# A change to a kernel

A Trainium2 kernel in raw Bass. Each change is traced through the code before it is run; then its result is given, and at the end why.

## The inputs

From the reference program:

~~~python
D_MODEL = 1024
BATCH = 1
SEQ = 128
DEPTH = 1
DEC_BATCH = 1
DEC_SEQ = 1024
PAST_LEN = 256
GRID_W = 64
CONV_W = D_MODEL // 2
DN_HEADS = 4
DK = 128
DV = 128
QK_W = DN_HEADS * DK
V_W = DN_HEADS * DV
D_MIX = CONV_W + V_W
D_FF = ((8 * D_MODEL // 3 + 127) // 128) * 128
CHUNK = 64
EPS = 1e-6
IN_COLS = 3 * CONV_W + 2 * QK_W + 2 * V_W + 4 * DN_HEADS
kernel_name = "hybrid_conv_gdn_diffusion_step"
_drawn_inputs = setup_inputs
def setup_inputs(seed: int = 0) -> dict:
    key = jax.random.key(seed)
    ks = jax.random.split(key, 24)
    nrm = lambda k, shape, s: jax.random.normal(k, shape, jnp.float32) * s
    dt = jnp.exp(jax.random.uniform(ks[10], (DEPTH, 2, DN_HEADS), jnp.float32,
                                    np.log(1e-3), np.log(1e-1)))
    return {
        "x_prompt": nrm(ks[0], (BATCH, SEQ, D_MODEL), 1.0),
        "x_sample": nrm(ks[1], (DEC_BATCH, DEC_SEQ, D_MODEL), 1.0),
        "state_deltanet": nrm(ks[2], (DEC_BATCH, DEPTH, 2, DN_HEADS, DK, DV), 0.3),
        "c": nrm(ks[3], (DEC_BATCH, D_MODEL), 1.0),
        "c_ctx": nrm(ks[4], (D_MODEL,), 1.0),
        "w_ada": nrm(ks[5], (DEPTH, D_MODEL, 6 * D_MODEL), 0.5 * D_MODEL ** -0.5),
        "b_ada": nrm(ks[6], (DEPTH, 6 * D_MODEL), 0.02),
        "norm1_w": 1.0 + nrm(ks[7], (DEPTH, D_MODEL), 0.02),
        "w_in": nrm(ks[8], (DEPTH, D_MODEL, IN_COLS), D_MODEL ** -0.5),
        "conv_a_w": nrm(ks[9], (DEPTH, 3, CONV_W), 0.5),
        "qkv_conv_w": nrm(ks[11], (DEPTH, 3, 2 * QK_W + V_W), 0.5),
        "a_log": jnp.log(jax.random.uniform(ks[12], (DEPTH, 2, DN_HEADS), jnp.float32, 1.0, 16.0)),
        "dt_bias": dt + jnp.log(-jnp.expm1(-dt)),
        "o_norm_w": 1.0 + nrm(ks[13], (DEPTH, DV), 0.02),
        "w_out": nrm(ks[14], (DEPTH, D_MIX, D_MODEL), D_MIX ** -0.5),
        "norm2_w": 1.0 + nrm(ks[15], (DEPTH, D_MODEL), 0.02),
        "w_up": nrm(ks[16], (DEPTH, D_MODEL, 2 * D_FF), D_MODEL ** -0.5),
        "ffn_conv_w": nrm(ks[17], (DEPTH, 3, 3, D_FF), 1.0 / 3.0),
        "w_down": nrm(ks[18], (DEPTH, D_FF, D_MODEL), D_FF ** -0.5),
        "final_norm_w": 1.0 + nrm(ks[19], (D_MODEL,), 0.02),
    }
def setup_inputs(seed=0):
    import zlib
    import numpy as np
    out = dict(_drawn_inputs(seed))
    spreads = {}
    factors = {'state_deltanet': 2.838, 'o_norm_w': 22.394, 'norm2_w': 8.0, 'final_norm_w': 8.153}
    for name, (base, spread) in spreads.items():
        noise = np.random.default_rng([zlib.crc32(name.encode()), seed]).standard_normal(out[name].shape)
        drawn = base * np.exp(spread * noise) if base else spread * noise
        out[name] = __import__('jax').numpy.asarray(drawn.astype(out[name].dtype))
    for name, factor in factors.items():
        out[name] = (out[name] * factor).astype(out[name].dtype)
    return out
~~~

## The kernel

This version passes the check below. Parts that the changes do not touch are left out, as marked.

~~~python
import numpy as np
import concourse.bass as bass
from concourse import mybir
from concourse.alu_op_type import AluOpType as ALU
F32 = mybir.dt.float32
F32R = mybir.dt.float32r
I32 = mybir.dt.int32
ACT = mybir.ActivationFunctionType
P = 128
D = 1024
KT = D // P
LAT, CTX = 1024, 128
T = LAT + CTX
TW = 384
# ... lines 15 to 17 left out
H = 4
TT_ = T // P
# ... lines 20 to 28 left out
MATS = ["ident", "ones", "UI", "LI", "US", "LS"]
# ... lines 30 to 49 left out
B_TAIL = B_FFN + 1 + 16 * GROUPS
ORDER = [4, 5, 6, 7, 12, 8, 9, 10, 11, 0, 1, 2, 3]
# ... lines 52 to 57 stand in the diff
    p, f = np.meshgrid(np.arange(P), np.arange(P), indexing="ij")
    m = {"ident": p == f, "ones": p >= 0, "UI": p <= f, "LI": p >= f, "US": p < f, "LS": p > f}
# ... lines 60 to 84 left out
def build(nc, const, preds, xT, s0, wts, y_out, s_out, yc_d, g_d):
# ... lines 86 to 101 left out
    onw = place("onw", [P, 1], F32)
# ... lines 103 to 179 left out
    dl = []
# ... lines 181 to 190 left out
    for d in range(2):
        dl[d]["og"] = put(f"og{d}", [P, H, P])
# ... lines 193 to 203 left out
    oTok = place("oTok", [P, TT_, H, P], F32, blk(28))
# ... lines 205 to 220 left out
    ps = nc.alloc_psum_tensor("ps", [P, 8, 512], F32)
    def ada_bank(m):
        return 5 if m == 1 else 6
    def mat(name):
        k = C_MAT + MATS.index(name) * P
        return cst[:, k:k + P]
    def bank3(side, n):
        return ps[:, 3 * side + n, 0:TW]
# ... lines 229 to 232 left out
    names = ("cst_in mat_in x_in0 x_in1 x_in2 x_in3 s0_in0 s0_in1 st_out0 st_out1 bias_set z_init ffn_init oz "
             "wh_ready wl_ready ada_used modrow_ready modps_ready sc_zero mod_ready tok_ps tok_done tok_out0 tok_out1 ssk_done lnk_ready sc_ready sq_ready "
             "sq_used sq_last st_done rstd_ready u_ready hH_ready hL_ready blk_done side_free0 side_free1 conv_step "
             "conv_done tanh_done qkv_done yc_out0 yc_out1 yc_high yc_low gate_out gate_last abt_ready g_act g_dve g_pe sc_tab q_out grow_out "
             "level_in0 level_in1 level_in2 level_in3 low_in0 low_in1 low_out level_mask level_sum level_exp kk_done level_done lane0 lane1 lane2 lane_free solved "
             "ycA_in ycB_in x2_in0 x2_in1 x2_in2 x2_in3 M1_ps M1_copy M2_ps mixH mixL fc_done gelu_done "
             "pH_ready pL_ready pL_last y_ready dve_step act_step").split()
    loaded = "kv_in q_in gb_in lz_in og_in".split()
    steps = ("r_mask q_decayed o_sq o_scaled gb_exp r_exp ke vnew tt_off tt_low o_ln o_rs o_add "
             "y_val tt_diag tx_diag z_copy state pt vb o_red o_sum o_final ks qs ty ds out trq q_sq q_sum qk fin zz tt21").split()
    s = {n: nc.alloc_semaphore(n) for n in names + steps + [f"{n}_{d}" for n in loaded for d in range(2)]}
    raw_in = [nc.alloc_semaphore(f"raw_in{k}") for k in range(RAW)]
    ada_in = [nc.alloc_semaphore(f"ada_in{k}") for k in range(ARAW)]
    y_sent = [nc.alloc_semaphore(f"y_sent{b}") for b in range(KT)]
    side_free = [s["side_free0"], s["side_free1"]]
    def units(eng, lo, hi, body):
        n = (hi - lo) // 4
        if n > 1:
            with eng.Fori(0, n) as i:
                for u in range(4):
                    body(i * 4 + (lo + u), lo + u, i)
        else:
            n = 0
        for w in range(lo + 4 * n, hi):
# ... lines 257 to 260 left out
    def landed_at(eng, what, d, n):
        eng.wait_ge(s[f"{what}_{d}"], 16 * n)
    def seen(eng, what, d, n):
        if n > 0:
            eng.wait_ge(s[what], 2 * n - 1 + d)
    def done(ins, what):
        ins.then_inc(s[what], 1)
    def tile_of(d, x):
        return x if d == 0 or x == TT_ - 1 else TT_ - 2 - x
    def rows_of(c):
        return slice(CH * c, CH * c + CH)
    def heads(k):
        return ps[:, k, :].rearrange("p (h n) -> p h n", h=H)
# ... lines 274 to 282 left out
    LAST = TT_ - 1
    def kk_bank(t):
        return 7 - t % 2
    def ended(x):
# ... lines 287 to 292 stand in the diff
        return [(d, tile_of(d, x - 2), x - 6) for d in range(2)] if 6 <= x <= LAST + 1 else []
    with nc.Block() as block:
        @block.sync
        def _(sp):
# ... lines 297 to 321 left out
            def x_again(q):
                sp.dma_start(X[:, 2 * q:2 * q + 2, :], xT[:, 2 * q:2 * q + 2, :]).then_inc(s[f"x2_in{q}"], 16)
# ... lines 324 to 341 left out
            for v in range(RAW + 8, U_OUT + 2 + RAW):
# ... lines 343 to 360 left out
                for t in {20: (4,), 21: (5, 6), 22: (7,), 23: (8,)}.get(v, ()):
                    sp.wait_ge(s["level_done"], t - 3)
                    level_load(t)
                for t in {20: (2,), 21: (3, 4), 22: (5, 6), 23: (7,), 24: (8,), 25: (9, 10)}.get(v, ()):
# ... lines 365 to 368 left out
            for k in range(2):
                sp.wait_ge(s[f"tok_out{k}"], 16 * TT_)
# ... lines 371 to 379 stand in the diff
                    b, t = dl[d], tile_of(d, y)
                    seen(sp, "q_decayed", d, y)
                    r = t * 2 * H + d * H
                    sp.dma_start(b["gb"][:], grow_d[r:r + H, 1, :].unsqueeze(0).broadcast_to([P, H, P])
                                 ).then_inc(s[f"gb_in_{d}"], 16)
                for d in range(2):
                    b, t = dl[d], tile_of(d, y)
# ... lines 387 to 389 left out
                for d in range(2):
                    b, t = dl[d], tile_of(d, y)
# ... lines 392 to 394 left out
                for d in range(2):
                    b, t = dl[d], tile_of(d, y)
                    seen(sp, "qk", d, y)
# ... lines 398 to 403 left out
                if y == 0:
                    sp.wait_ge(s["gate_last"], 16)
                    sp.wait_ge(s["gate_out"], 16 * (N_GATE - 1))
                    for d in range(2):
                        og_load(d, tile_of(d, 4), 0)
                    for k in range(2):
# ... lines 410 to 435 stand in the diff
                sp.dma_start(y_out[:, b, :], X[:, b, :]).then_inc(y_sent[b], 16)
            for b in range(KT):
# ... lines 438 to 440 left out
        def delta_pool(pool):
            gp = nc.gpsimd
            def square(d, t, i):
                b = dl[d]
                seen(pool, "o_sum", d, i)
                done(gp.tensor_tensor(b["osq"][:], oTok[:, t], oTok[:, t], ALU.mult), "o_sq")
            def scale(d, t, i):
                b = dl[d]
                seen(pool, "o_rs", d, i + 1)
                done(gp.tensor_tensor(oTok[:, t], oTok[:, t], along(b["rs"][:], P), ALU.mult), "o_scaled")
            for x in range(-1, TT_):
                y = x + 1
                if y < TT_:
                    for d in range(2):
                        b = dl[d]
                        landed_at(pool, "gb_in", d, y + 1)
                        seen(pool, "pt", d, y)
                        tri = cst[:, C_TRI + P * d:C_TRI + P * d + P]
                        done(gp.tensor_tensor(b["R"][:], b["gb"][:], per_head(tri), ALU.add), "r_mask")
                for d, t, i in summed(x):
                    seen(pool, "o_add", d, x)
                    square(d, t, i)
# ... lines 463 to 471 stand in the diff
                    scale(d, t, i)
            seen(pool, "o_add", 0, TT_)
            square(0, LAST, 4)
            scale(0, LAST, 4)
        def delta_act(act):
            A = nc.scalar.activation
            def first_out(d, x):
                seen(act, "out", d, x + 1)
                done(A(oTok[:, tile_of(d, x)], heads(bank_of(d)[2]), ACT.Copy), "o_add")
            def log_mean(d, i):
                b = dl[d]
                seen(act, "o_sum", d, i + 1)
                seen(act, "o_scaled", d, i)
                done(A(b["rs"][:], b["red"][:], ACT.Ln, scale=1.0 / P, bias=biases[:, 1:2]), "o_ln")
            def root(d, i):
                b = dl[d]
                seen(act, "o_ln", d, i + 1)
                done(A(b["rs"][:], b["rs"][:], ACT.Exp, scale=-0.5), "o_rs")
            def key_end(d, y):
                b, t = dl[d], tile_of(d, y)
                landed_at(act, "kv_in", d, y + 1)
# ... lines 493 to 497 left out
                done(last, "ke")
            def new_values(d, x):
                seen(act, "ty", d, x + 1)
                done(A(dl[d]["Y"][:], heads(bank_of(d)[0]), ACT.Copy, scale=(-1.0 if x < LAST else 1.0)), "vnew")
            for x in range(-1, TT_):
                y = x + 1
                if y < TT_:
                    for d in range(2):
                        b, t = dl[d], tile_of(d, y)
                        seen(act, "r_mask", d, y + 1)
# ... lines 508 to 516 stand in the diff
                if y < TT_:
                    key_end(0, y)
                    act.wait_ge(s["M2_ps"], y + 1)
                    act.wait_ge(s["tx_diag"], y + 1)
                    for d in range(2):
# ... lines 522 to 524 left out
                        for c in range(2):
                            r = slice(CH * c + Q * d, CH * c + Q * d + Q)
                            f = slice(CH * c + Q - Q * d, CH * c + 2 * Q - Q * d)
                            A(b["TT"][y % 2][r, :, f], ps[r, 1, o:o + P].rearrange("p (h n) -> p h n", h=H), ACT.Copy,
# ... lines 529 to 531 left out
                        done(A(TX[r, :, f], ps[r, 1, o:o + P].rearrange("p (h n) -> p h n", h=H), ACT.Copy, scale=-1.0),
# ... lines 533 to 535 left out
                for d, t, i in summed(x):
                    log_mean(d, i)
                for d, t, i in summed(x):
                    root(d, i)
                if 0 <= x < LAST // 2:
                    first_out(0, x)
                if y < TT_:
# ... lines 543 to 545 left out
                    A(qsq, heads(bank_of(0)[3]), ACT.Square).then_inc(s["q_sq"], 1)
                if 0 <= x < LAST // 2:
                    first_out(1, x)
                if x == LAST:
                    seen(act, "out", 1, TT_)
                    done(A(oTok[:, LAST], heads(bank_of(0)[2]), ACT.Copy), "o_add")
                if y < TT_:
                    for d in range(2):
                        own, other = rows_of(d), rows_of(1 - d)
                        seen(act, "tt21", d, y + 1)
                        src = ps[own, bank_of(d)[1], 2 * P:4 * P].rearrange("p (h n) -> p h n", h=H)
                        done(A(dl[d]["TT"][y % 2][own, :, other], src, ACT.Copy, scale=-1.0), "tt_low")
            log_mean(0, 4)
            root(0, 4)
        def delta_dve(dve):
            V = nc.vector
            def wanted(d, x):
                b, t = dl[d], tile_of(d, x)
                seen(dve, "ks", d, x + 1)
                seen(dve, "vb", d, x + 1)
                for h in range(H):
                    last = V.scalar_tensor_tensor(b["Y"][:, h, :], heads(bank_of(d)[0])[:, h, :],
                                                  SC[:, t, d, BG + h:BG + h + 1], b["vb"][:, h, :], ALU.mult, ALU.subtract)
                done(last, "y_val")
            def new_state(d, x):
                b, t = dl[d], tile_of(d, x)
                seen(dve, "ds", d, ended(x))
                if x == LAST:
                    done(V.tensor_scalar(b["S"][:], heads(bank_of(d)[0]), 1.0, None, ALU.mult), "state")
                    return
                for h in range(H):
                    last = V.scalar_tensor_tensor(b["S"][:, h, :], b["S"][:, h, :], SC[:, t, d, CD + h:CD + h + 1],
                                                  heads(bank_of(d)[0])[:, h, :], ALU.mult, ALU.add)
                done(last, "state")
            def second_out(d, x):
                t = tile_of(d, x)
                seen(dve, "out", d, x + 1)
                done(V.tensor_tensor(oTok[:, t], oTok[:, t], heads(bank_of(d)[2]), ALU.add), "o_add")
            def sum_squares(d, t, i):
                b = dl[d]
                seen(dve, "o_sq", d, i + 1)
                seen(dve, "o_ln", d, i)
                done(V.tensor_reduce(b["red"][:], b["osq"][:], mybir.AxisListType.X, ALU.add), "o_red")
                seen(dve, "o_red", d, i + 1)
                done(V.scalar_tensor_tensor(b["red"][:], ssq[:, t, :], P * P * EPS, b["red"][:], ALU.mult, ALU.add), "o_sum")
            def finish(d, t, i, k):
# ... lines 592 to 598 stand in the diff
            def middle(y):
                dve.wait_ge(s["M1_ps"], y + 1)
                for c in range(2):
                    r = slice(CH * c, CH * c + Q)
                    src = ps[r, 1, 0:2 * P].rearrange("p (d h n) -> p d h n", d=2, h=H)
                    last = V.tensor_scalar(M1[r], src, 1.0, None, ALU.mult)
                last.then_inc(s["M1_copy"], 1)
            def diagonal(y):
                for d in range(2):
                    b, t = dl[d], tile_of(d, y)
                    inv = (XT, XN)[d][t // 4][:, :, lane_of(t, d)].rearrange("p n h -> p h n")
                    done(V.tensor_tensor(b["TT"][y % 2][:].rearrange("p h (b n) -> p h b n", n=Q),
                                         inv.unsqueeze(2).broadcast_to([P, H, 4, Q]),
                                         d32(4).unsqueeze(1).broadcast_to([P, H, 4, Q]), ALU.mult), "tt_diag")
                for d in range(2):
                    t, own = tile_of(d, y), rows_of(d)
# ... lines 615 to 620 left out
            def values(d, y):
                b, t = dl[d], tile_of(d, y)
                landed_at(dve, "kv_in", d, y + 1)
                seen(dve, "y_val", d, y)
                done(V.tensor_tensor(b["vb"][:], b["kv"][:, H:2 * H, :], along(field_of(t, d, BT), P), ALU.mult), "vb")
            def weights(d, y):
                b = dl[d]
                seen(dve, "qk", d, y + 1)
                seen(dve, "r_exp", d, y + 1)
                done(V.tensor_tensor(b["PT"][y % 2][:], heads(bank_of(d)[3]), b["R"][:], ALU.mult), "pt")
            for x in range(-1, TT_):
                y = x + 1
                scan, pre = x >= 0, y < TT_
                if scan and x < LAST:
                    wanted(0, x)
                if pre:
                    if y == 0:
                        dve.wait_ge(s["solved"], 2)
                    if y == LAST:
                        dve.wait_ge(s["solved"], 3)
                    middle(y)
                if scan and x < LAST:
                    wanted(1, x)
                for d, t, i in closed(x):
# ... lines 645 to 662 stand in the diff
                        src = ps[0:CH, bank_of(d)[1], 0:2 * P].rearrange("p (h n) -> p h n", h=H)
                        done(V.tensor_scalar(dl[d]["LZ"][0:CH], src, 1.0, None, ALU.mult), "z_copy")
                if LAST // 2 <= x < LAST:
                    second_out(0, x)
                if pre:
                    dve.wait_ge(s["q_sq"], y + 1)
                    V.tensor_reduce(ssq[:, tile_of(0, y), :], qsq, mybir.AxisListType.X, ALU.add).then_inc(s["q_sum"], 1)
# ... lines 670 to 676 stand in the diff
            M = nc.tensor.matmul
            def turn(k, src):
                for h in range(H):
                    last = nc.tensor.transpose(ps[:, k, h * P:h * P + P], src(h), mat("ident"))
                return last
            def by_head(k, left, right, start=True, stop=True):
                for h in range(H):
                    last = M(ps[:, k, h * P:h * P + P], left(h), right(h), start=(start if start is not None else h == 0),
                             stop=(stop if stop is not None else h == H - 1))
                return last
            def with_state(d, x):
                b, t = dl[d], tile_of(d, x)
# ... lines 689 to 691 left out
                done(by_head(bank_of(d)[0], lambda h: QKV[:, H + h, t * P:t * P + P], lambda h: b["S"][:, h, :]), "ks")
                seen(pe, "q_decayed", d, x + 1)
                seen(pe, "o_add", d, x)
                done(by_head(bank_of(d)[2], lambda h: b["qd"][:, h, :], lambda h: b["S"][:, h, :], start=None, stop=False), "qs")
            def solve(d, x):
                b = dl[d]
                src = b["Y"] if x < LAST else b["vb"]
                if x < LAST:
# ... lines 700 to 704 left out
                done(by_head(bank_of(d)[0], lambda h: b["TT"][x % 2][:, h, :], lambda h: src[:, h, :]), "ty")
            def to_state(d, x):
# ... lines 707 to 709 left out
                if x != LAST - 1:
                    done(by_head(bank_of(d)[0], lambda h: b["ke"][x % 2][:, h, :], lambda h: b["Y"][:, h, :]), "ds")
            def within(d, x):
                b = dl[d]
                seen(pe, "vnew", d, x + 1)
                seen(pe, "pt", d, x + 1)
                if x == LAST:
                    seen(pe, "o_add", d, x)
                k = bank_of(d if x < LAST else 0)[2]
                done(by_head(k, lambda h: b["PT"][x % 2][:, h, :], lambda h: b["Y"][:, h, :],
                             start=(None if (x, d) == (LAST, 0) else False), stop=(False if (x, d) == (LAST, 0) else None)), "out")
            def final(d, t, i, k):
                seen(pe, "o_final", d, i)
                seen(pe, "o_scaled", d, i + 1)
                done(turn(k, lambda h: oTok[:, t, h, :]), "fin")
# ... lines 725 to 728 left out
            def first_products(y):
# ... lines 730 to 738 left out
                last.then_inc(s["M1_ps"], 1)
            def second_products(y):
                pe.wait_ge(s["M1_copy"], y + 1)
# ... lines 742 to 752 left out
                last.then_inc(s["M2_ps"], 1)
# ... lines 754 to 764 left out
            def fourth_products(y):
                for d in range(2):
                    b = dl[d]
                    seen(pe, "z_copy", d, y + 1)
                    for h in range(H):
# ... lines 770 to 773 left out
                        else:
                            last = M(ps[CH:P, 5, o:o + CH], mid, b["TT"][y % 2][0:CH, h, 0:CH], start=True, stop=True)
                    done(last, "tt21")
            def queries(d, x, y):
                b, t = dl[d], tile_of(d, y)
                landed_at(pe, "q_in", d, y + 1)
                seen(pe, "pt", d, y)
                seen(pe, "o_final", d, x - 5)
                if d == 0:
                    pe.wait_ge(s["q_sq"], y)
                done(by_head(bank_of(d)[3], lambda h: QKV[:, H + h, t * P:t * P + P], lambda h: b["q"][:, h, :]), "qk")
            def query_rows(y):
                seen(pe, "pt", 0, y + 1)
                turn(bank_of(0)[3], lambda h: dl[0]["q"][:, h, :]).then_inc(s["trq"], 1)
            def closing(x):
                for d, t, i in closed(x):
                    seen(pe, "pt", d, min(x + 1, TT_))
                    pe.wait_ge(s["q_sq"], min(x + 1, TT_))
                    final(d, t, i, bank_of(d)[3])
            pe.wait_ge(s["solved"], 2)
            pe.wait_ge(s["level_done"], TT_)
            for x in range(-1, TT_):
                y = x + 1
                scan, pre = x >= 0, y < TT_
                if scan and x < LAST:
                    with_state(0, x)
                closing(x)
                if y == LAST:
# ... lines 802 to 804 left out
                if scan and x < LAST:
                    with_state(1, x)
                if scan:
# ... lines 808 to 813 left out
                if scan:
# ... lines 815 to 818 left out
                if scan:
                    within(0, x)
                if pre:
                    query_rows(y)
                if scan:
# ... lines 824 to 830 stand in the diff
                pool.wait_ge(s["wh_ready"], u + 1)
                nc.gpsimd.tensor_tensor(wL[:, u4 % 2, :], raw[:, u4 % RAW, :],
# ... lines 833 to 849 left out
            for j in range(4):
                for k in range(3):
# ... lines 852 to 856 left out
                    for t in LEVEL_TILES.get(w + 2, ()):
                        level_sum(t)
            for g in range(N_GATE):
                w = U_GATE + g
                low(w + 2, w + 2)
                if g < N_GATE - 1:
                    pool.wait_ge(side_free[w % 2], w // 2 + 1)
                    pool.dma_start(g_d[:, g, :], acc[:]).then_inc(s["gate_out"], 16)
            delta_pool(pool)
            units(pool, U_OUT + 2, U_FFN + 2, lambda u, u4, i: low(u, u4))
            def p_low(f, slot, cnt):
                pool.wait_ge(s["pH_ready"], cnt)
                nc.gpsimd.tensor_tensor(pL[:, slot, :], fa[:, f % 2, :], pH[:, slot, :].bitcast(F32),
# ... lines 870 to 885 left out
        def _(act):
# ... lines 887 to 893 left out
            def ada_rows(m):
# ... lines 895 to 897 left out
                A(modrow[:, m % 2, :], ps[:, ada_bank(m), :], ACT.Copy).then_inc(s["modrow_ready"], 1)
# ... lines 899 to 914 left out
            def norm_rstd(k, rs, side):
# ... lines 916 to 920 left out
                A(rs[:], rs[:], ACT.Exp, scale=-0.5).then_inc(s["rstd_ready"], 1)
# ... lines 922 to 951 left out
            def token_major(n):
                if n == 0:
                    act.wait_ge(s["abt_ready"], 1)
                    act.wait_ge(s["modps_ready"], 6)
                act.wait_ge(s["tok_ps"], n + 1)
                if n >= 2:
                    act.wait_ge(s[f"tok_out{n % 2}"], 16 * (n // 2))
                copied = A(stage[n % 2][:], heads(6), ACT.Copy)
                if n < TT_:
                    if n >= 2:
                        act.wait_ge(s["ssk_done"], n - 1)
                    copied = A(sqst[n % 2][:], heads(6), ACT.Square)
                copied.then_inc(s["tok_done"], 1)
# ... lines 965 to 973 stand in the diff
                high(b + 2, b + 2, 0)
                if b == U_AB:
# ... lines 976 to 980 left out
                if p:
                    act.wait_ge(s["conv_done"], p)
# ... lines 983 to 997 stand in the diff
                A(gA[:], ab[:, :, 0:8], ACT.Exp, scale=-1.0).then_inc(s["g_act"], 1)
                act.wait_ge(s["g_dve"], 2)
                A(gL[:], gL[:], ACT.Exp, scale=-1.0)
                A(gC[:], gC[:], ACT.Exp, scale=-1.0).then_inc(s["g_act"], 1)
# ... lines 1002 to 1004 left out
                A(cst[:, C_ALOG:C_ALOG + 8], cst[:, C_ALOG:C_ALOG + 8], ACT.Exp).then_inc(s["g_act"], 1)
            def table_sums():
                act.wait_ge(s["g_pe"], 1)
                def gp(k):
                    return ps[:, 7, 72 * k:72 * k + 72].rearrange("p (t d h) -> p t d h", d=2, h=H)
                A(GT[:, 1, :], ps[:, 7, 0:72], ACT.Copy)
                A(gB[:].rearrange("p t c -> p (t c)"), ps[:, 7, 72:144], ACT.Copy)
                A(SC[:, :, :, CD:CD + 4], gp(2), ACT.Exp).then_inc(s["g_act"], 1)
# ... lines 1013 to 1015 left out
            def table_fields():
                act.wait_ge(s["sc_tab"], 1)
                v4 = lambda t: t.rearrange("p t (d h) -> p t d h", d=2)
                A(SC[:, :, :, KE:KE + 4], v4(gB[:]), ACT.Exp)
                A(SC[:, :, 0, BG:BG + 4], la[:, :, 0:H], ACT.Exp)
                A(SC[:, :, 1, BG:BG + 4], GT[:, 0, :].rearrange("p (t c) -> p t c", c=2 * H)[:, :, H:2 * H],
                  ACT.Exp).then_inc(s["g_act"], 1)
            def table_rows():
                act.wait_ge(s["g_pe"], 2)
                A(grow[:].rearrange("p k n -> p (k n)"), ps[0:TT_ * 8, 7, 0:2 * P], ACT.Copy).then_inc(s["g_act"], 1)
            def level_exp(t):
                r = gbA[t % 4]
                act.wait_ge(s["level_sum"], t + 1)
                A(r[:], r[:], ACT.Exp)
                A(gbL[t % 2][CH:P], gbL[t % 2][CH:P], ACT.Exp).then_inc(s["level_exp"], 1)
            for b in range(U_CONV):
# ... lines 1032 to 1040 stand in the diff
                for k in range(3):
                    b = U_CONV + 3 * j + k
                    act.wait_ge(s["blk_done"], b + 1)
                    high(b + 2, b + 2, 0)
                    if k == 0:
                        if j:
                            act.wait_ge(s["yc_out1"], 16 * j)
                        for n in range(NT):
                            last = A(ccb[:, n * TW:n * TW + TW], bank3(b % 2, n), ACT.Copy)
# ... lines 1050 to 1057 stand in the diff
                        if j:
                            act.wait_ge(s["yc_out0"], 16 * j)
                        A(ycH[:], ccb[:], ACT.Copy).then_inc(s["yc_high"], 1)
# ... lines 1061 to 1073 left out
            act.dma_start(g_d[:, N_GATE - 1, :], acc[:]).then_inc(s["gate_last"], 16)
            act.wait_ge(s["gate_last"], 16)
            delta_act(act)
            seen(act, "o_final", 0, 5)
            seen(act, "o_final", 1, 4)
            for h in range(H):
                A(oH[:, h, :].rearrange("p (t n) -> p t n", n=P), oTok[:, :, h, :], ACT.Copy).then_inc(s["mixH"], 1)
# ... lines 1081 to 1089 left out
            def gt_block(f, side):
                if not isinstance(f, int) or f:
                    act.wait_ge(s["fc_done"], f)
                evac_rows(side, gs, gc, 1).then_inc(side_free[side], 1)
            def gelu(f, f4):
                act.wait_ge(s["fc_done"], f + 1)
                A(fa[:, f4 % 2, :], fa[:, f4 % 2, :], ACT.Gelu_apprx_tanh).then_inc(s["gelu_done"], 1)
            def p_high(f, f4, slot, side, nfree):
                act.wait_ge(side_free[side], nfree)
                A(pH[:, slot, :], fa[:, f4 % 2, :], ACT.Copy).then_inc(s["pH_ready"], 1)
# ... lines 1100 to 1134 left out
        def _(dve):
# ... lines 1136 to 1142 left out
            V.tensor_scalar(onw[:], cst[:, C_ON:C_ON + 1], 0.5, None, ALU.mult).then_inc(s["oz"], 1)
# ... lines 1144 to 1150 left out
            def add_bias(lo, hi, n):
                dve.wait_ge(s["modps_ready"], hi)
# ... lines 1153 to 1197 left out
            def conv3(chain, w, done):
# ... lines 1199 to 1207 left out
                last.then_inc(done, 1)
# ... lines 1209 to 1222 left out
            def table_alpha():
                ab = ps[:, 7, 288:432].rearrange("p (t c) -> p t c", c=16)
# ... lines 1225 to 1255 left out
            for b in range(U_CONV):
                if b == U_TOK:
# ... lines 1258 to 1260 left out
                if b % 2 and b < 8:
                    m = 2 + b // 2
                    add_bias(m, m + 1, m + 1 if m < 5 else m + 2)
                    if m == 4:
# ... lines 1265 to 1274 stand in the diff
                dve.wait_ge(s["kk_done"], t + 1)
                dve.wait_ge(s["level_exp"], t + 1)
                if t == 0:
                    dve.wait_ge(s["tok_ps"], 2 * TT_)
                if t == LAST:
# ... lines 1280 to 1283 left out
                for q in range(4):
                    r = slice(Q * q, Q * q + Q)
                    def of_both(lo):
                        return heads(kk_bank(t))[r, :, lo:lo + Q].unsqueeze(1).broadcast_to([Q, 2, H, Q])
                    def decay(lo):
                        return gbA[t % 4][r, :, lo:lo + Q].rearrange("p (d h) n -> p d h n", d=2)
# ... lines 1290 to 1296 left out
                V.tensor_tensor(gbL[t % 2][0:CH].rearrange("p (d h) n -> p d h n", d=2),
                                heads(kk_bank(t))[CH:P, :, 0:CH].unsqueeze(1).broadcast_to([CH, 2, H, CH]),
# ... lines 1299 to 1391 left out
            for h in range(H):
                dve.wait_ge(s["mixH"], h + 1)
                V.tensor_tensor(oL[:, h, :].rearrange("p (t n) -> p t n", n=P), oTok[:, :, h, :],
                                oH[:, h, :].bitcast(F32).rearrange("p (t n) -> p t n", n=P),
                                ALU.subtract).then_inc(s["mixL"], 1)
            def residual(b, side, ob, gate):
                xs = (lambda lo, hi: X[:, ob, lo:hi])
                for n in range(NT):
                    lo, hi = n * TW, min((n + 1) * TW, LAT)
# ... lines 1401 to 1419 left out
            def conv9(f, f4, side, nfree, beside=None):
# ... lines 1421 to 1426 left out
                for dy in range(3):
                    for dx in range(3):
# ... lines 1429 to 1438 left out
                        if (dy, dx) == (2, 2):
                            last.then_inc(s["fc_done"], 1)
# ... lines 1441 to 1445 left out
            def product(f, f4, side, ndone):
                dve.wait_ge(s["gelu_done"], f + 1)
# ... lines 1448 to 1499 left out
        def _(pe):
# ... lines 1501 to 1587 left out
            for u in range(2, U_TOK):
                model_block(u, u, (u % 2, u // 2), lambda k, u=u: ada_in_window(u, k))
            def token_major(n):
                half, t = divmod(n, TT_)
                if n:
                    pe.wait_ge(s["tok_done"], n)
                else:
                    pe.wait_ge(s["modrow_ready"], 6)
                pe.wait_ge(s["qkv_done"], 2 * H if half else H)
                for h in range(H):
                    last = nc.tensor.transpose(ps[:, 6, h * P:h * P + P], QKV[:, (0 if half else H) + h, t * P:t * P + P],
                                               mat("ident"))
                last.then_inc(s["tok_ps"], 1)
            def table_turn():
                pe.wait_ge(side_free[U_AB % 2], U_AB // 2 + 1)
                pe.wait_ge(s["mod_ready"], 7)
                for t in range(TT_):
                    last = M(ps[:, 7, 288 + 16 * t:304 + 16 * t], abT[:, t * P:t * P + P], mat("ident")[0:16, 0:16],
                             start=True, stop=True)
                last.then_inc(s["abt_ready"], 1)
            def table_sums():
                pe.wait_ge(s["g_dve"], 4)
                for d in range(2):
                    for k, m in enumerate((("UI", "LS"), ("LI", "US"))[d]):
                        M(ps[:, 7, 72 * k:72 * k + 72].rearrange("p (t c) -> p t c", c=8)[:, :, 4 * d:4 * d + 4],
                          mat(m), la[:, :, 4 * d:4 * d + 4], start=True, stop=True)
                M(ps[:, 7, 144:216], mat("ones"), la[:].rearrange("p t c -> p (t c)"), start=True,
                  stop=True).then_inc(s["g_pe"], 1)
            def table_rows():
                pe.wait_ge(s["g_act"], 4)
                pe.wait_ge(s["sc_tab"], 1)
                for k in range(2):
                    last = nc.tensor.transpose(ps[0:TT_ * 8, 7, k * P:k * P + P], GT[:, k, :], mat("ident"))
                last.then_inc(s["g_pe"], 1)
            def pairs(t):
# ... lines 1623 to 1628 left out
                for h in range(H):
                    K = QKV[:, H + h, t * P:t * P + P]
# ... lines 1631 to 1644 stand in the diff
                        pairs(t)
            for u in range(U_TOK, N_Z):
# ... lines 1647 to 1654 left out
                return oH[:, k - 4, :], oL[:, k - 4, :]
            def mix_ready(k):
# ... lines 1657 to 1669 stand in the diff
                if k >= 4:
                    pe.wait_ge(s["mixL"], k - 3)
# ... lines 1672 to 1766 left out
~~~

## The check

Each version is built for the chip and then run in the instruction-level simulator with its race detector on. The run must end, and the outputs must be finite and agree with the reference within bounds. A version can fail by a data race, a semaphore race, a deadlock, NaN or inf, wrong values, a read of memory that it has not written, or a refusal by the build. The simulator fills memory that was never written with NaN and refuses most reads of bytes that still belong to an earlier tile. The race detector takes semaphore waits and drains, with what follows from them, as order. Queue order serves between TensorE's matmuls and transposes, except in the row-tile case below; on another engine it does not order a compute instruction's write after an earlier compute instruction's read, whatever the distance. It also counts as data races, when nothing orders them, two engines on one PSUM bank and 32-partition quadrant, reads included; two matmuls from different row tiles of one tiling mode into one bank and quadrant; and two Pool instructions in which different Q7 cores both read or both write the same 16 partitions, the cores being counted from each operand's start partition. A wait on an engine's compute instruction covers its earlier compute instructions. Most reads of SBUF or PSUM bytes last written under another tensor's name are refused, padding included.

## Change 1, to the kernel above

~~~diff
--- before.py
+++ after.py
@@ -52,6 +52,8 @@
 SLOT = [8, 9, 10, 11, 4, 5, 6, 7, 0, 1, 2, 3]
 U_AB = ORDER.index(N_QKV)
 U_TOK = 9
+TOKENS = {9: (0, 1), 10: (2, 3, 4), 11: (5, 6, 7), 12: (8, 9, 10, 11), 13: (12, 13, 14, 15), 14: (16, 17)}
+TOKEN_SLOT = {2: (0, 3), 3: (0, 3, 6), 4: (0, 2, 4, 6)}
 LEVEL_TILES = {15: (0,), 16: (1, 2), 17: (3, 4), 18: (5, 6), 19: (7,), 20: (8,)}
 N_UNITS = N_ADA + N_SPLIT
 def constants():
@@ -287,6 +289,8 @@
         return x + 1 if x < LAST - 1 else x
     def bank_of(d):
         return range(4 * d, 4 * d + 4)
+    def gate_tile(d, i):
+        return dl[d]["og" if i < 3 else "R" if i == 3 else "gb"]
     def summed(x):
         return [(d, tile_of(d, x - 1), x - 5) for d in range(2)] if 5 <= x <= LAST else []
     def closed(x):
@@ -371,9 +375,9 @@
             sp.wait_ge(s["blk_done"], N_Z)
             sp.wait_ge(side_free[(N_Z - 1) % 2], (N_Z - 1) // 2 + 1)
             def og_load(d, t, i):
-                if i:
+                if i and i < 3:
                     seen(sp, "o_final", d, i)
-                sp.dma_start(dl[d]["og"][:], g_d[:, :, t * P:t * P + P]).then_inc(s[f"og_in_{d}"], 16)
+                sp.dma_start(gate_tile(d, i)[:], g_d[:, :, t * P:t * P + P]).then_inc(s[f"og_in_{d}"], 16)
             sp.wait_ge(s["low_out"], 16 * TT_)
             for y in range(TT_):
                 for d in range(2):
@@ -410,26 +414,26 @@
                         sp.dma_start(ycA[:, 2 * k:2 * k + 2, :].bitcast(F32), yc_d[:, 4 * k:4 * k + 2, :].bitcast(F32)).then_inc(s["ycA_in"], 16)
             for d in range(2):
                 og_load(d, tile_of(d, 5), 1)
+            for d in range(2):
+                og_load(d, tile_of(d, 6), 2)
+            for d in range(2):
+                seen(sp, "pt", d, TT_)
+                og_load(d, tile_of(d, 7), 3)
+            og_load(0, LAST, 4)
             sp.wait_ge(s["M2_ps"], TT_)
             for d in range(2):
                 seen(sp, "tt_diag", d, TT_)
+                seen(sp, "ks", d, LAST)
             sp.wait_ge(s["tx_diag"], TT_)
             sp.wait_ge(s["q_sum"], TT_)
             for k in range(2):
                 sp.dma_start(ycB[:, 2 * k:2 * k + 2, :].bitcast(F32),
                              yc_d[:, 4 * k + 2:4 * k + 4, :].bitcast(F32)).then_inc(s["ycB_in"], 16)
-            for i in range(2, 4):
-                for d in range(2):
-                    og_load(d, tile_of(d, 4 + i), i)
-            og_load(0, TT_ - 1, 4)
+            for q in range(4):
+                x_again(q)
             for d in range(2):
                 seen(sp, "state", d, LAST)
                 sp.dma_start(s_out[:, d, :, :], dl[d]["S"][:]).then_inc(s[f"st_out{d}"], 16)
-            for d in range(2):
-                seen(sp, "qk", d, TT_)
-                seen(sp, "ks", d, LAST)
-            for q in range(4):
-                x_again(q)
             units(sp, ahead, N_UNITS, after_split)
             for b in range(0, KT, 2):
                 sp.wait_ge(s["y_ready"], b + 1)
@@ -463,9 +467,9 @@
                 if y < TT_:
                     for d in range(2):
                         b = dl[d]
-                        seen(pool, "gb_exp", d, y + 1)
-                        landed_at(pool, "q_in", d, y + 1)
                         if y < LAST:
+                            seen(pool, "gb_exp", d, y + 1)
+                            landed_at(pool, "q_in", d, y + 1)
                             seen(pool, "qs", d, y)
                             done(gp.tensor_tensor(b["qd"][:], b["gb"][:], b["q"][:], ALU.mult), "q_decayed")
                 for d, t, i in summed(x):
@@ -508,9 +512,10 @@
                         for h in range(H):
                             last = A(b["R"][:, h, :], b["R"][:, h, :], ACT.Exp, bias=SC[:, t, d, NG + h:NG + h + 1])
                         done(last, "r_exp")
-                    for d in range(2):
-                        b = dl[d]
-                        done(A(b["gb"][:], b["gb"][:], ACT.Exp), "gb_exp")
+                    if y < LAST:
+                        for d in range(2):
+                            b = dl[d]
+                            done(A(b["gb"][:], b["gb"][:], ACT.Exp), "gb_exp")
                 if x >= 0:
                     for d in range(2):
                         new_values(d, x)
@@ -592,7 +597,7 @@
                 b = dl[d]
                 seen(dve, "fin", d, i + 1)
                 landed_at(dve, "og_in", d, i + 1)
-                done(V.scalar_tensor_tensor(oTok[:, t], heads(k), onw[:, 0:1], b["og"][:], ALU.mult, ALU.mult),
+                done(V.scalar_tensor_tensor(oTok[:, t], heads(k), onw[:, 0:1], gate_tile(d, i)[:], ALU.mult, ALU.mult),
                      "o_final")
             def d32(n):
                 return cst[:, C_D32:C_D32 + P].rearrange("p (b n) -> p b n", n=Q)[:, 0:n]
@@ -645,18 +650,23 @@
                     finish(d, t, i, bank_of(d)[3])
                 if pre:
                     diagonal(y)
-                if scan and x != LAST - 1:
+                if scan and x < LAST - 1:
                     new_state(0, x)
                 if pre:
                     for d in range(2):
                         values(d, y)
                     weights(0, y)
+                if x == LAST:
+                    for d, t, i in summed(x):
+                        sum_squares(d, t, i)
+                if x == LAST:
+                    new_state(0, x)
                 if scan and x != LAST - 1:
                     new_state(1, x)
                 if pre:
                     weights(1, y)
-                for d, t, i in summed(x):
-                    sum_squares(d, t, i)
+                    for d, t, i in summed(x):
+                        sum_squares(d, t, i)
                 if pre:
                     for d in range(2):
                         seen(dve, "zz", d, y + 1)
@@ -670,7 +680,7 @@
                 if LAST // 2 <= x < LAST:
                     second_out(1, x)
             for d, t, i in closed(TT_):
-                finish(d, t, i, bank_of(d)[3])
+                finish(d, t, i, bank_of(1)[2 + d])
             sum_squares(0, LAST, 4)
             finish(0, LAST, 4, bank_of(1)[2])
         def delta_pe(pe):
@@ -824,7 +834,6 @@
                     within(1, x)
                 if pre:
                     fourth_products(y)
-            closing(TT_)
         @block.gpsimd
         def _(pool):
             def low(u, u4):
@@ -965,9 +974,8 @@
                 act.wait_ge(s["tok_done"], n + 1)
                 half = n // TT_ * H
                 act.dma_start(tok_d[:, n % TT_, half:half + H, :], stage[n % 2][:]).then_inc(s[f"tok_out{n % 2}"], 16)
-            def tokens(b, k):
-                n = 3 * (b + 1 - U_TOK) + k
-                if 0 <= n < 2 * TT_:
+            def tokens(b, lo, hi):
+                for n in TOKENS.get(b + 1, ())[lo:hi]:
                     token_major(n)
             def qkv_block(b):
                 act.wait_ge(s["blk_done"], b + 1)
@@ -983,15 +991,14 @@
                 evac_rows(b % 2, zs, zc, 0).then_inc(side_free[b % 2], 1)
                 if b % 2 and b < 8:
                     ada_rows(2 + b // 2)
-                tokens(b, 0)
-                tokens(b, 1)
+                tokens(b, 0, 2)
                 act.wait_ge(s["conv_done"], p + 1)
                 if p:
                     act.wait_ge(s["qkv_done"], p)
                 A(tb[:], acc[:], ACT.Tanh).then_inc(s["tanh_done"], 1)
                 if b == U_TOK - 1:
                     table_exps()
-                tokens(b, 2)
+                tokens(b, 2, 4)
             def table_exps():
                 act.wait_ge(s["abt_ready"], 1)
                 ab = ps[:, 7, 288:432].rearrange("p (t c) -> p t c", c=16)
@@ -1032,9 +1039,9 @@
                 qkv_block(b)
                 if b == U_TOK:
                     table_sums()
-                if b == U_TOK + 1:
+                if b == U_TOK + 2:
                     key_norms()
-                if b == U_TOK + 2:
+                if b == U_TOK + 3:
                     table_fields()
                     table_rows()
             for j in range(4):
@@ -1050,8 +1057,7 @@
                         last.then_inc(side_free[b % 2], 1)
                     for t in LEVEL_TILES.get(b + 1, ()):
                         level_exp(t)
-                    for n in range(3):
-                        tokens(b, n)
+                    tokens(b, 0, 4)
                     if k == 2:
                         act.wait_ge(side_free[b % 2], b // 2 + 1)
                         act.wait_ge(s["qkv_done"], N_QKV)
@@ -1265,10 +1271,10 @@
                         scale_of(sc2, 4, C_N2)
                 if b == U_TOK - 1:
                     table_alpha()
-                for n in range(3 * (b + 1 - U_TOK), 3 * (b + 2 - U_TOK)):
-                    if 0 <= n < TT_:
+                for n in TOKENS.get(b + 1, ()):
+                    if n < TT_:
                         key_squares(n)
-                if b == U_TOK + 1:
+                if b == U_TOK + 2:
                     table_fields()
             AB = XN
             def level(t):
@@ -1631,14 +1637,14 @@
                     last = M(ps[:, kk_bank(t), h * P:h * P + P], K, K, start=True, stop=True)
                 last.then_inc(s["kk_done"], 1)
             def beside(u, k):
-                n = 3 * (u - U_TOK) + k // 3
-                if k % 3 == 0 and 0 <= n < 2 * TT_:
-                    token_major(n)
+                for n, slot in zip(TOKENS.get(u, ()), TOKEN_SLOT.get(len(TOKENS.get(u, ())), ())):
+                    if k == slot:
+                        token_major(n)
                 if (u, k) == (U_TOK, 1):
                     table_turn()
                 if (u, k) == (U_TOK + 1, 5):
                     table_sums()
-                if (u, k) == (U_TOK + 3, 5):
+                if (u, k) == (U_TOK + 4, 1):
                     table_rows()
                 for n, t in enumerate(LEVEL_TILES.get(u, ())):
                     if k == 1 + 4 * n:
@@ -1657,13 +1663,21 @@
                 if k == 0:
                     pe.wait_ge(s["ycA_in"], 32)
                     for d in range(2):
-                        seen(pe, "o_final", d, 4)
+                        seen(pe, "o_final", d, 3)
                         seen(pe, "state", d, LAST)
                         seen(pe, "vnew", d, TT_)
                     seen(pe, "o_add", 0, TT_)
+                if k == 1:
+                    for d, t, i in closed(TT_):
+                        seen(pe, "o_scaled", d, i + 1)
+                        for h in range(H):
+                            last = nc.tensor.transpose(ps[:, bank_of(1)[2 + d], h * P:h * P + P], oTok[:, t, h, :], mat("ident"))
+                        done(last, "fin")
                 if k == 2:
                     pe.wait_ge(s["ycB_in"], 32)
+                if k == 3:
                     seen(pe, "o_scaled", 0, 5)
+                    seen(pe, "o_final", 0, 4)
                     for h in range(H):
                         last = nc.tensor.transpose(ps[:, bank_of(1)[2], h * P:h * P + P], oTok[:, LAST, h, :], mat("ident"))
                     done(last, "fin")
~~~

### Trace

1. The diff, in order.
- Constants: `TOKENS` and `TOKEN_SLOT` map units 9 to 14 to token transposes (bank 6, `tok_ps`, `tok_done`).
- `gate_tile`: the gate rows go to `og` for i < 3, to `R` for i = 3, and to `gb` for i = 4.
- SP `og_load`: the `o_final` wait is kept only for i = 1 and 2, and the target is `gate_tile`.
- SP tail: loads 2, 3 and 4 move ahead of ycB. A `pt` wait precedes load 3, `ks` moves up, `x_again` moves ahead of the state stores, and the `qk` wait goes.
- Pool and ACT: `gb_exp` and its waits are limited to y < LAST.
- DVE: `finish` reads `gate_tile`; `sum_squares` and `new_state` are reordered; the last pair reads banks 6 and 7.
- PE: `closing(TT_)` goes, and its transposes move to k == 1 of the mix; the last tile moves to k == 3.
- Token calls on ACT, DVE and PE now follow `TOKENS`; `key_norms`, `table_fields` and `table_rows` move by one unit.

2. Token schedule. The table holds 2+3+3+4+4+2 = 18 entries, which is 2*TT_ with TT_ = 1152/128 = 9. PE issues n = 0, 1 at u = 9 and slots 0, 3; n = 8 to 11 at u = 12 and slots 0, 2, 4, 6; n = 16, 17 at u = 14. ACT consumes `TOKENS.get(b + 1)` in the same order, as `tokens(b,0,2)` and `tokens(b,2,4)`, and at b = 13 as `tokens(b,0,4)`. For n = 9 PE needs `qkv_done` at 8; the old formula 3*(u-9) also put n = 9 at u = 12, slot 0, so slot 2 is no earlier. Is `key_norms` too early? n = 8 belongs to b = 11, and the call is now at b == U_TOK+2 = 11, after `qkv_block`. DVE runs `key_squares(8)` in that same block, before `table_fields`. PE `table_rows` moves to (13, 1), and the ACT side to b = 12, where it follows. The token sequence closes.

3. Tile reuse of `R` for i = 3. Pool writes it in `r_mask`, ACT in `r_exp`, and DVE reads it in `weights`, which signals `pt`. SP runs `seen(sp, "pt", d, TT_)` before each load, a wait for 17+d. `weights` waited on `r_exp`, and `r_exp` on `r_mask`, so all three accesses precede the load. `R` and the gate slice are both [P, H, P]-sized. Safe as data.

4. Tile reuse of `gb` for i = 4. Its last row load is y = 8. At y = 8, Pool waits `gb_in` at 16*9, then reads in `r_mask`. ACT no longer exponentiates there, and Pool skips `q_decayed`. The `pt` value 17 for d = 0 carries that `r_mask`. The earlier `q_decayed` reads at y = 7 were awaited by SP before the y = 8 row load. `qd` at y = 8 never had a consumer: `with_state` runs only for x < LAST. This closes on the `pt` wait.

5. The semaphore of these loads. Every load, whatever its tile, ends in `.then_inc(s[f"og_in_{d}"], 16)`. The waits are `landed_at(dve, "og_in", d, i + 1)`, that is 16, 32, 48, 64, and for d = 0 also 80. Before the change each load i > 0 waited on `o_final` i, issued by a `finish` that had itself waited for 16*i. So one load was in flight per semaphore. Does something still separate them?
- Load 0: issued at y == 0, awaited at 16 in `closed(6)`.
- Load 1: `seen(sp,"o_final",d,1)` requires that finish. Separated.
- Load 2: `o_final` d, 2, from the finish at x = 7. Separated.
- Load 3: `if i and i < 3` is false, so only `pt` d, 9 holds it.

6. When does `pt` d, 9 come relative to the wait for 48? DVE at x = 7, y = 8 runs `closed(7)` (finish i = 1), then `weights(0,8)` and `weights(1,8)`, giving `pt` 17 and 18. Finish i = 2, which waits for 48, belongs to x = 8, later in DVE order. SP can therefore issue load 3 while load 2 is outstanding. `pt` says nothing about load 2: `weights` waits on `qk` and `r_exp`, neither of which depends on it. SP itself has no `og_in` wait between them.

7. Could queue order save it? Both loads come from SP. The Trainium skill's DMA page says that completion is not FIFO per issuing engine, that a semaphore climbs one per SDMA engine, and that with two DMAs sharing one semaphore a wait can pass before the earlier has fully landed. With `og_in_0` at 32, load 2 may add 15 and load 3 add 1, giving 48 with one share of `og` stale. Load 4 adds a third contributor for d = 0: `og_load(0, LAST, 4)` follows directly, so the waits for 48 and 64 are both exposed. The final 80 is a total and is sound. The code's habit elsewhere agrees: `raw_in{k}`, `x2_in{q}` and `level_in0..3` are separate, while `ycA_in` is awaited only at its total of 32.

8. Remaining places: the moved transposes. `closed(9)` gives i = 3 for both d, to banks 6 and 7. k == 0 awaited `o_final` d, 3 (finish i = 2, whose d = 1 read was bank 7), and `o_add` 0, 9, after the bank 6 adds. `o_scaled` d, 4 comes from Pool `summed(8)`. DVE waits `fin` d, 4 and reads `bank_of(1)[2 + d]`, the same banks. k == 3 waits `o_final` 0, 4 before refilling bank 6. DVE reaches `sum_squares(0, LAST, 4)` after these finishes, which need only k == 1, so no cycle appears. The mix's own banks are left out.

9. DVE order at x = 8: `sum_squares` i = 3 needs `o_sq`, from Pool after `o_add` d, 8, produced at x = 7. This does not depend on `new_state(0,8)`. ACT's `log_mean` follows `o_sum`. No deadlock.

10. SP tail: dropping `qk` leaves `q_sum` at 9, which follows `q_sq`, `trq` and, by PE order, both `qk` products. `ks` d, 8 now precedes ycB and still precedes `x_again`. The placement of X, ycB and these tiles is left out, so overlap cannot be checked beyond those waits.

11. Weighing. Tile contents and PSUM banks are ordered by `pt`, `o_final` and `o_add`. The printed lines leave two or three DMAs concurrent on `og_in_0` and two on `og_in_1`, with intermediate waits for 48 and 64. Nothing orders those waits against the later increments. The possible stale `og` read is its consequence, so the semaphore fault should be met first. The forecast is a semaphore race on `og_in`.

Verdict before the run: it fails with a semaphore race (chance of passing: 7 in 100).

### Result

The version failed with a semaphore race.

~~~text
SemaphoreRace: DVE (I-3699) waits for semaphore $235 og_in_0 >= 48, which can be met by SP (I-598) (incremented it to 48) and also by SP (I-605) (incremented it to 80): on hardware the wait may pass after either.
~~~

## Trying a fix

Steps 5 to 7 found it: DVE's I-3699 awaits `og_in_0` >= 48, which load 2 (I-598, to 48) completes while load 4 (I-605, to 80) is equally unordered. Loads 3 and 4 need other counters; `gb_in` and `q_in`, finished at 144, spare new allocations.

~~~diff
--- before.py
+++ after.py
@@ -292,4 +292,6 @@
     def gate_tile(d, i):
         return dl[d]["og" if i < 3 else "R" if i == 3 else "gb"]
+    def gate_landed(i):
+        return ("og_in", i + 1) if i < 3 else ("gb_in" if i == 3 else "q_in", TT_ + 1)
     def summed(x):
         return [(d, tile_of(d, x - 1), x - 5) for d in range(2)] if 5 <= x <= LAST else []
@@ -378,5 +380,5 @@
                 if i and i < 3:
                     seen(sp, "o_final", d, i)
-                sp.dma_start(gate_tile(d, i)[:], g_d[:, :, t * P:t * P + P]).then_inc(s[f"og_in_{d}"], 16)
+                sp.dma_start(gate_tile(d, i)[:], g_d[:, :, t * P:t * P + P]).then_inc(s[f"{gate_landed(i)[0]}_{d}"], 16)
             sp.wait_ge(s["low_out"], 16 * TT_)
             for y in range(TT_):
@@ -597,5 +599,6 @@
                 b = dl[d]
                 seen(dve, "fin", d, i + 1)
-                landed_at(dve, "og_in", d, i + 1)
+                what, n = gate_landed(i)
+                landed_at(dve, what, d, n)
                 done(V.scalar_tensor_tensor(oTok[:, t], heads(k), onw[:, 0:1], gate_tile(d, i)[:], ALU.mult, ALU.mult),
                      "o_final")
~~~

`og_in` keeps loads 0 to 2, each separated by `o_final`. The `pt` wait for tile 9 follows both `r_mask`, after `gb_in` reached 144, and `qk`, after `q_in` reached 144. Loads 3 and 4 then raise separate counters to 160, and their finishes await exactly that. Left-out uses of these counters and the placement under the earlier `x_again` remain risks; no allocation is added. Chance of passing: 82 in 100.

The patched version passed the check.

The run confirms that, with loads 3 and 4 counted on `gb_in_{d}` and `q_in_0`, the check finds no race; the patched version was not run on a chip. It cures the fault without a new wait, and the early loads stay. It gives up only the separate meaning of `gb_in_0`, `gb_in_1` and `q_in_0`. "The `pt` wait for tile 9" is the wait for the ninth `pt`, of y = 8. The `q_in` loads are left out; their total rests on the wait in `queries`. No other place to mend shows.

## Why change 1 failed

The rule is that, where only the count shows that the loads have landed, a wait for an intermediate count is sound only if each load's increment that it does not count is ordered after the wait, or after the increments that it counted. The Trainium skill's DMA page gives the reason: the engines of one DMA increment independently, so two loads in flight can fill one count together.

Before the change, the `o_final` wait ahead of every load i > 0 kept one load in flight per semaphore. `if i and i < 3:` took it from loads 3 and 4.

The trace in hindsight. The forecast was right, by the real cause. Steps 5 to 7 decided it and hold: the `pt` wait frees the tile but leaves the counts unordered, and step 7 foresaw load 4 as a further contributor.

Step 10 used the PE order of the `qk` products, whose calls lie in left-out lines. The printed `pt` waits cover them anyway, since `weights` waits on `qk`. Steps 8 and 10 left the mix's banks and the placement of X and ycB open. The patched version keeps those parts and passed, so the simulator raised nothing there; that says nothing about a chip. The runs showed no second fault.

To carry over. When a change redirects some loads of a stream to other tiles and drops the wait on the consumer, check whether they still share a semaphore that is awaited at an intermediate count; a free destination tile does not keep the counts apart.
